# A change to a kernel

A Trainium2 kernel in raw Bass. Each change is traced through the code before it is run; then its result is given, and at the end why.

## The inputs

From the reference program:

~~~python
D_MODEL = 1024
BATCH = 1
SEQ = 256
DEPTH = 1
MIX = D_MODEL // 2
GM_CHUNK = 128
GM_GROUPS = 4
GM_GW = MIX // GM_GROUPS
CONV_WIDTH = 4
LRU_BLOCKS = 8
LRU_BW = MIX // LRU_BLOCKS
LRU_C = 8.0
N_HEADS = 8
HEAD_DIM = MIX // N_HEADS
N_KV = 2
HPG = N_HEADS // N_KV
CMP_LEN = 32
CMP_STRIDE = 16
SLC_LEN = 64
SLC_TOPN = 8
WIN = 512
Q_BLOCK = 128
NSA_Q = N_HEADS * HEAD_DIM
NSA_KV = N_KV * HEAD_DIM
POOL_WINDOWS = (2, 4, 8, 16)
POOL_GROUPS = len(POOL_WINDOWS)
POOL_GW = MIX // POOL_GROUPS
N_BRANCH = 4
N_GROUPS = 4
EXPERTS_PER_GROUP = 4
N_EXPERTS = N_GROUPS * EXPERTS_PER_GROUP
EXPERT_TOPK = 2
D_EXPERT = D_MODEL // 2
EPS = 1e-6
NEG_INF = -1e30
FORCE_SCORE = 1e6
IN_SPLITS = (MIX, MIX, MIX, MIX, NSA_Q, 6 * NSA_KV, 3 * N_HEADS, MIX, N_BRANCH * D_MODEL)
N_IN = sum(IN_SPLITS)
_gather_bg = jax.vmap(jax.vmap(_gather_blocks))
DEPTH_2 = 2
CHUNK = 64
HEAD_DIM_2 = 64
NORM_EPS = 1e-6
D_RWKV = D_MODEL // 2
N_RWKV_HEADS = D_RWKV // HEAD_DIM_2
D_CONV = D_MODEL // 2
def setup_inputs(seed=0):
    out = dict(first_inputs(seed))
    for name, value in second_inputs(seed + 1).items():
        if name != "x":
            out[name + "_2"] = value
    return out
def setup_inputs(seed=0):
    import zlib
    import numpy as np
    out = dict(_drawn_inputs(seed))
    spreads = {}
    factors = {'gm_norm_g': 8.0,
     'gm_b': 2.703,
     'lru_ba': 8.0,
     'lru_bx': 8.0,
     'cmp_pe': 8.0,
     'pool_scale': 2.914,
     'router_b_expert': 4.842,
     'a_lnx_g_2': 4.844,
     'a_lnx_b_2': 3.607,
     'b_ln_g_2': 3.477,
     'b_ln_b_2': 3.665,
     'c_q_norm_g_2': 7.591,
     'c_k_norm_g_2': 8.0,
     'router_b_group': 8.0}
    for name, (base, spread) in spreads.items():
        noise = np.random.default_rng([zlib.crc32(name.encode()), seed]).standard_normal(out[name].shape)
        drawn = base * np.exp(spread * noise) if base else spread * noise
        out[name] = jnp.asarray(drawn.astype(out[name].dtype))
    for name, factor in factors.items():
        out[name] = (out[name] * factor).astype(out[name].dtype)
    return out
~~~

## The kernel

This version passes the check below. Parts that the changes do not touch are left out, as marked.

~~~python
import numpy as np
import concourse.bass as bass
from concourse import mybir
from contextlib import ExitStack
FP32 = mybir.dt.float32
BF16 = mybir.dt.bfloat16
F32R = mybir.dt.float32r
ACT = mybir.ActivationFunctionType
ALU = mybir.AluOpType
AX = mybir.AxisListType
P = 128
D = 1024
T = 256
KD = D // P
MIX = 512
MT = MIX // P
TT = T // P
UNIT = 2048
UC = UNIT // KD
# ... lines 20 to 26 left out
N_CMP = 15
N_FOX = 16
# ... lines 29 to 33 left out
NEG = -1e30
# ... lines 35 to 37 left out
ARENA = 26368
SIDES_2 = ["gu0", "gu1", "kk0", "kk1", "bo0", "bo1", "conv", "ln1", "ln2"] + [f"hs{n}" for n in range(8)] + ["f"]
SCALE = HD ** -0.5
MOE_STEPS = N_EXP * D_EXP // UC
FFN_STEPS = D_FF // UC
def offsets(parts):
    at, table = 0, {}
# ... lines 45 to 93 left out
DIAG_RUNS = [6, 6, 8, 6, 6, 14, 16]
# ... lines 95 to 109 left out
    both = np.stack([g, u], 4).transpose(3, 0, 2, 1, 4, 5).reshape(-1, 2, P, UNIT)
# ... lines 111 to 131 left out
def lay_out(a):
# ... lines 133 to 142 left out
    down = a["moe_w_down"][0].reshape(-1, D)
# ... lines 144 to 146 left out
    ab = column_units(a["a_w_in_2"][0])
# ... lines 148 to 185 left out
def build(nc, x, gains, stream, small_1, cmp_w1, small_2, consts, out):
    n_units = stream.shape[0]
    with ExitStack() as ctx:
# ... lines 189 to 191 left out
        def S(name):
            if name not in sems:
                sems[name] = ctx.enter_context(nc.semaphore("s_" + name))
            return sems[name]
        ring = sb("ring", [P, RING, UNIT])
        con = sb("con", [P, W_C])
        sm1 = sb("sm1", [P, W_1])
        sm2 = sb("sm2", [P, W_2])
        X = sb("X", [P, TT, D])
        G = sb("G", [P, 2, D])
        H = sb("H", [P, KD, T])
        SQ = sb("SQ", [P, KD, T])
        rstd = sb("rstd", [P, T])
        tiny = sb("tiny", [P, 256])
        with nc.sbuf_tensor("arena", [P, ARENA], FP32) as arena:
            pass
# ... lines 208 to 211 left out
        F = sb("F", [P, TT, D])
        with nc.sbuf_tensor("junk", [P, TT, 2 * D], BF16) as junk:
            pass
        sil = sb("sil", [P, TT, UC])
        hid = sb("hid", [P, 2, TT, UC])
        spare = sb("spare", [P, D // 2])
        h_hi, h_lo = h_2[:, 0, :, :], h_2[:, 1, :, :]
        bank = [ctx.enter_context(nc.psum_tensor(f"bank{n}", [P, 512], FP32)) for n in range(8)]
        sums = bank[0:4]
        def C(name):
            a, w = OFF_C[name]
            return con[:, a:a + w]
        def P1(name):
            a, w = OFF_1[name]
            return sm1[:, a:a + w]
# ... lines 227 to 229 left out
        def tiles(ap, n):
            return ap.rearrange("p (m t) -> p m t", m=n)
# ... lines 232 to 275 left out
        route = SQ[:, :, :].rearrange("p k t -> p (k t)")[:, 0:512]
        route_pick = tiles(route[:, 112:144], 2)
        gsum, rt_w2 = route[:, 56:64], route[:, 286:288]
# ... lines 279 to 325 left out
        ss_p, ss_n, rp, rn, ss_t = small(200, 4), small(204, 2), small(206, 2), small(208, 2), small(210, 2)
        rc, qg8, minus_half = small(212, 32), small(104, 1), small(244, 1)
        GROUPS = (["u0", "u1", "v0", "v1", "ga0", "ga1", "re0", "re1", "q0", "q1", "kvc", "ks", "vs", "kks", "kw", "vw", "kkw",
                   "g24", "xd0", "xd1"] + [f"mg{n}" for n in range(16)])
        GI = {name: n for n, name in enumerate(GROUPS)}
        PARTS = ["ks", "kks", "kw", "kkw", "g24"]
        FULL, unit = {}, 0
# ... lines 333 to 339 left out
        for kind, order in (("ab", AB_ORDER), ("c", range(PROJ_C))):
# ... lines 341 to 343 left out
        SIDES = ["gm0", "gm1", "hid_halves", "hid", "kvc2", "wa0", "wa1", "wx0", "wx1", "po0", "po1", "route"] + SIDES_2
        SI = {name: n for n, name in enumerate(SIDES)}
        N_SLOTS = N_HEADS * N_TYPES
        D_UNITS = {"proj": 0, "branch": PROJ_1, "w_out": PROJ_1 + BRANCH, "moe": PROJ_1 + BRANCH + SQUARE}
        at = D_UNITS["moe"] + 3 * MOE_STEPS
# ... lines 349 to 390 left out
        TURN0, HI0, H32, n_turn, n_hi, n_32 = {}, {}, {}, 0, 0, 0
        for name in ("proj", "moe", "ffn0", "ab", "ffn1", "ffn2", "c", "ffn3"):
            TURN0[name], HI0[name], H32[name] = n_turn, n_hi, n_32
            n_turn += STEPS.get(name, -1) + 1
            n_hi += 0 if name == "ab" else 4
            n_32 += 4 if name in ("proj", "moe", "ab", "c") else 0
        NORMS = ["proj", "moe", "ffn0", "ab", "ffn1", "ffn2", "c", "ffn3", "end"]
# ... lines 398 to 404 stand in the diff
        GAIN_POST = {name: len(NORMS) - 1 + n for n, name in enumerate(["ffn0"] + POSTS)}
        def sums_ready(name, t):
            of = SUMS[name][0]
            if t == 0:
                return "sums_0", NB[name]
            return "unit_used", D_UNITS[of] + (3 * STEPS[of] if of in STEPS else SQUARE)
# ... lines 411 to 458 left out
        def _(pool):
            chain = [0]
            def link(ins):
                chain[0] += 1
                ins.then_inc(S("pool_chain"), 1)
                pool.wait_ge(S("pool_chain"), chain[0])
# ... lines 465 to 467 left out
            def post_power(name):
                kind = SUMS[name][1]
# ... lines 470 to 497 left out
            src, dst = win_a, win_b
            for m, w in enumerate(WINDOWS):
# ... lines 500 to 508 left out
                src, dst = dst, src
# ... lines 510 to 528 left out
        def _(act):
            chain = [0]
            def link(ins):
                chain[0] += 1
                ins.then_inc(S("act_chain"), 1)
                act.wait_ge(S("act_chain"), chain[0])
            def evac(name, dst, func, scale=1.0):
# ... lines 536 to 542 left out
                act.activation(dst, src, func, scale=scale).then_inc(S("proj_free"), 1)
            def root_mean(name, scale=1.0 / D, eps=0, width=T):
                act.wait_ge(S("side_full"), SI[name] + 1)
                act.activation(rstd[:, 0:width], bank[7][:, 0:width], ACT.Sqrt, bias=C("eps")[:, eps:eps + 1], scale=scale)\
                   .then_inc(S("side_free"), 1)
            def split(name, n):
                unit = D_UNITS[name] + n
                act.wait_ge(S(f"unit{unit % RING}"), 16 * (unit // RING + 1))
# ... lines 551 to 565 stand in the diff
                        act.activation(junk[:, t, 0:512], sums[2 * t][:, :], ACT.Square, scale=scale,
                                       accum_out=ss_p[:, 2 * t:2 * t + 1]).then_inc(S("ss_p"), 1)
                        act.wait_ge(S("fg"), at + 2 * t + 1)
# ... lines 569 to 576 left out
                    if name in SCALED:
                        pre_sums(name, t)
                        turned_in(name, t)
# ... lines 580 to 585 stand in the diff
                else:
                    act.wait_ge(S("x_new"), 2 * (NB[name] - 1) + t + 1)
                act.activation(SQ[:, 4 * t:4 * t + 4, :] if name == "proj" else tiles(junk[:, t, D:2 * D], 4),
                               tiles(X[:, t, :], 4), ACT.Square, scale=1.0 / 32,
                               accum_out=ss_n[:, t:t + 1]).then_inc(S("ss_n"), 1)
# ... lines 591 to 597 stand in the diff
                    else:
# ... lines 599 to 605 stand in the diff
            for n in range(2):
                evac(f"u{n}", u[:, 2 * n:2 * n + 2, :], gelu)
# ... lines 608 to 630 left out
            def exp(n):
# ... lines 632 to 635 left out
                for t in range(TT):
                    if n % 3 == 0:
                        dst, src = p_cmp[:, t * P:t * P + N_CMP], att_s[:, b, t * 16:t * 16 + N_CMP]
                    else:
                        a, z = (0, P) if t == 0 else (P, 3 * P)
                        dst, src = att_p[n % 3][:, a:z], att_s[:, b, a:z]
# ... lines 642 to 649 left out
            def run_mg(j, half):
# ... lines 651 to 657 left out
                    act.activation(hid_c[:, :, 0:N_CMP], tiles(bank[7][:, 0:32], 2)[:, :, 0:N_CMP], gelu).then_inc(S("side_free"), 1)
# ... lines 659 to 663 left out
                if j in (7, 8, 9, 10):
                    name, dst, bias = (("wa0", th_r, hb_a), ("wa1", th_r, hb_a), ("wx0", th_i, hb_x),
# ... lines 666 to 680 left out
                if j == 13:
                    act.wait_ge(S("log_a"), 1)
                    act.activation(th_i[:, :, :], th_r[:, :, :], ACT.Tanh).then_inc(S("tanh_l"), 1)
                    act.activation(th_r[:, :, :], th_r[:, :, :], ACT.Exp).then_inc(S("decay"), 1)
# ... lines 685 to 687 left out
            def run_slot(n):
                if n < N_SLOTS:
                    exp(n)
                if 2 <= n < N_SLOTS + 2:
# ... lines 692 to 704 stand in the diff
                    if at is not None:
                        split(*at)
                def silu(s, t):
                    if s == 0:
                        act.wait_ge(S("rn"), 2 * NB[name] + t + 1)
                    if t == 0:
                        act.wait_ge(S("gu_0"), GU0[name] + s + 1)
                    else:
                        act.wait_ge(S("unit_used"), D_UNITS[name] + place_A(name, s) + 2)
                    act.activation(sil[:, t, :], bank[4 + t][:, 0:UC], ACT.Silu, scale=rn[:, t:t + 1]).then_inc(S("silu"), 1)
                def hid_in(s, ts):
                    act.wait_ge(S("hid_turned"), TURN0[name] + s + ts.start + 1)
                    tok = slice(P * ts.start, P * ts.stop)
                    act.activation(hid_2[:, s % 2, :, 0, tok], tiles(bank[6][:, :], 2)[:, :, tok], ACT.Copy).then_inc(S("hid_hi"), 1)
# ... lines 719 to 726 stand in the diff
                    hid_in(s - 1, range(0, 2))
                    split_at(3 * s + 3)
# ... lines 729 to 732 left out
                hid_in(last - 1, range(0, 2))
                split_at(3 * last + 3)
                silu(last, 1)
# ... lines 736 to 742 stand in the diff
            act.wait_ge(S("zeroed_2"), 1)
            evac("ab6", pr[:, 12:14, 1:1 + T], ACT.Copy)
# ... lines 745 to 761 left out
                act.activation(gup[:, 2 * n:2 * n + 2, :], tiles(bank[7][:, :], 2), ACT.Copy).then_inc(S("side_free"), 1)
# ... lines 763 to 810 left out
            act.wait_ge(S("side_full"), SI["ln1"] + 1)
            act.activation(e_mean, bank[7][:, 0:T], ACT.Copy, scale=1.0 / MIX).then_inc(S("side_free"), 1)
# ... lines 813 to 816 left out
            for m in range(MT):
                act.activation(H[:, MT + m, :], cacc[:, m, :], ACT.Silu, bias=P2("ln_b")[:, m:m + 1],
# ... lines 819 to 830 stand in the diff
                if n >= 2:
                    act.wait_ge(S("hn_done"), n - 1)
                act.activation(f_rs[:, n % 2, :], bank[7][:, :], ACT.Sqrt, bias=C("eps")[:, 0:1], scale=1.0 / HD)\
                   .then_inc(S("side_free"), 1)
            for n in range(8):
                split_ahead("c", n, C_SPLIT)
                act.wait_ge(S(FULL[f"c{n}"][0]), FULL[f"c{n}"][1])
                if n >= 2:
                    act.wait_ge(S("side_full"), SI[f"hs{n - 2}"] + 1)
                act.activation(f_sq[:, n % 2, :], bank[5 + GI[f"c{n}"] % 2][:, :], ACT.Square).then_inc(S("f_sq"), 1)
# ... lines 841 to 860 left out
            def fox_slot(n):
# ... lines 862 to 870 left out
                if 2 <= n < N_FOX + 2:
# ... lines 872 to 874 left out
                    act.activation(fat_t[:, n % 2, :], bank[2 + n % 2][:, 0:384], ACT.Copy)\
                       .then_inc(S("fpt_free"), 1)
# ... lines 877 to 883 stand in the diff
        @block.vector
        def _(dve):
            chain = [0]
            def link(ins):
                chain[0] += 1
                ins.then_inc(S("dve_chain"), 1)
                dve.wait_ge(S("dve_chain"), chain[0])
            def split(name, n):
                unit = D_UNITS[name] + n
# ... lines 893 to 901 stand in the diff
                if kind in ("add", "first"):
                    done = "x_new" if kind == "add" else "x_moe"
                    halves = [slice(512 * half, 512 * half + 512) for half in range(2)]
                    dve.tensor_tensor(X[:, t, halves[0]], sums[2 * t][:, :], X[:, t, halves[0]], ALU.add).then_inc(S("x_half"), 1)
                    dve.tensor_tensor(X[:, t, halves[1]], sums[2 * t + 1][:, :], X[:, t, halves[1]], ALU.add).then_inc(S(done), 1)
# ... lines 907 to 915 left out
                at = POSTS.index(name)
# ... lines 917 to 927 left out
            def gained(name, t):
                if t == 0:
                    dve.wait_ge(S("gain1"), 16 * (NB[name] + 1))
                if name in SCALED:
                    dve.wait_ge(S("rn"), 2 * NB[name] + t + 1)
                    ins = dve.scalar_tensor_tensor(F[:, t, :], X[:, t, :], rn[:, t:t + 1], G[:, 1, :], ALU.mult, ALU.mult)
                else:
                    ins = dve.tensor_tensor(F[:, t, :], X[:, t, :], G[:, 1, :], ALU.mult)
                ins.then_inc(S("hs"), 1)
# ... lines 937 to 943 stand in the diff
                    dve.tensor_tensor(h_lo[:, ks, tok], src, h_hi[:, ks, tok].bitcast(FP32), ALU.subtract).then_inc(S("h_lo"), 1)
                    if name in WITH_H:
                        dve.tensor_copy(H[:, ks, tok], src).then_inc(S("h_32"), 1)
# ... lines 947 to 1117 left out
            for n in range(4):
                if n == 3:
                    link(dve.tensor_scalar(SQ[:, :, :], SQ[:, :, :], 0.5, None, ALU.mult))
                for half in range(2):
                    unit = 2 * n + half
                    dve.wait_ge(S("unit_used"), D_UNITS["branch"] + unit + 1)
                    for b in range(2):
                        d0 = 4 * half + 2 * b
                        dst = SQ if n == 0 else H
# ... lines 1127 to 1129 left out
                        if n == 3:
                            dve.wait_ge(S("br_free"), 2 * unit + b + 1)
                            dve.scalar_tensor_tensor(SQ[:, d0:d0 + 2, :], H[:, d0:d0 + 2, :], 0.5, SQ[:, d0:d0 + 2, :],
                                                     ALU.mult, ALU.add).then_inc(S("merged"), 1)
# ... lines 1134 to 1201 stand in the diff
                    at = in_order(name, n)
                    if at is not None:
# ... lines 1204 to 1212 stand in the diff
                    tok = slice(P * ts.start, P * ts.stop)
                    dve.tensor_tensor(hid_2[:, s % 2, :, 1, tok], tiles(bank[6][:, :], 2)[:, :, tok],
                                      hid_2[:, s % 2, :, 0, tok].bitcast(FP32), ALU.subtract).then_inc(S("hid_done"), 1)
# ... lines 1216 to 1223 stand in the diff
                    hid_left(s - 1, range(0, 2))
                    split_at(3 * s + 3)
                    hid_made(s, 1)
                    split_at(3 * s + 4)
                    split_at(3 * s + 5)
                hid_made(last, 0)
                hid_left(last - 1, range(0, 2))
                split_at(3 * last + 3)
                hid_made(last, 1)
# ... lines 1233 to 1244 stand in the diff
            gated("ffn0")
            norms("ab")
            def shift(n):
                dve.wait_ge(S("proj_free"), GI[f"ab{n}"] + 1)
# ... lines 1249 to 1396 left out
            ins.then_inc(S("side_free"), 1)
            dve.wait_ge(S("gn_out"), MT)
            link(dve.tensor_tensor(H[:, 0:MT, :], H[:, 0:MT, :], bon[:, :, :], ALU.add))
            dve.tensor_tensor(H[:, 0:MT, :], H[:, 0:MT, :], gup[:, :, :], ALU.mult).then_inc(S("y_rw"), 1)
            dve.wait_ge(S("side_free"), SI["ln1"] + 1)
            dve.tensor_tensor(cacc[:, :, :], cacc[:, :, :], e_mean.unsqueeze(1).to_broadcast([P, MT, T]), ALU.subtract)\
               .then_inc(S("ln_centered"), 1)
            dve.wait_ge(S("side_free"), SI["ln2"] + 1)
# ... lines 1405 to 1416 stand in the diff
                dve.wait_ge(S("side_free"), SI[f"hs{n}"] + 1)
                link(dve.reciprocal(f_rs[:, n % 2, :], f_rs[:, n % 2, :]))
                gain = qg8 if n < 4 else P2("kg")
                dve.wait_ge(S("proj_free"), GI[f"c{n}"] + 1)
# ... lines 1421 to 1452 left out
            def fox_slot(n):
# ... lines 1454 to 1475 left out
                if n >= 4 and n % 2 == 0:
                    p = (n - 4) // 2
                    dve.wait_ge(S("fpv_done"), 2 * (p + 1))
                    dve.wait_ge(S("proj_free"), GI[f"c{12 + p // 2}"] + 1)
                    dve.scalar_tensor_tensor(f_o[:, p, :], f_gate[:, p, :], 1.0, bank[4][:, (p % 2) * T:(p % 2 + 1) * T],
# ... lines 1481 to 1487 stand in the diff
        @block.tensor
        def _(pe):
            def unit_ready(n, count=None):
                pe.wait_ge(S(f"unit{n % RING}"), 16 * (n // RING + 1) if count is None else count)
                return ring[:, n % RING, :].rearrange("p (k n) -> p k n", k=KD)
            def side_begin(name):
                if SI[name]:
                    pe.wait_ge(S("side_free"), SI[name])
                return bank[7]
            def halves(ps, w, x_hi, x_lo, terms):
                for a, (wp, xp) in enumerate(((0, x_hi), (1, x_hi), (0, x_lo))):
                    for k in range(terms):
                        ins = pe.matmul(ps, w(wp, k), xp[:, k, :], start=(a == 0 and k == 0), stop=(a == 2 and k == terms - 1))
                return ins
# ... lines 1502 to 1515 stand in the diff
                return parts(D_UNITS[name] + n, KD)
            def split_channels(ps, name, n):
                w = split_ready(name, n)
# ... lines 1519 to 1524 stand in the diff
                    for a, (wp, x) in enumerate(((0, h_hi), (1, h_hi), (0, h_lo))):
                        for k in range(KD):
                            ins = pe.matmul(ps[:, t * UC:(t + 1) * UC], x[:, k, t * P:(t + 1) * P], w[wp][:, k, :],
                                            start=(a == 0 and k == 0), stop=(a == 2 and k == KD - 1))
                ins.then_inc(S("unit_used"), 1)
            def group_begin(name):
                n = GI[name]
                if n >= 2:
                    pe.wait_ge(S("proj_free"), n - 1)
                return bank[5 + n % 2]
# ... lines 1535 to 1538 left out
            def project_tokens(ps, weights, width):
                for t in range(TT):
                    for k in range(KD):
                        ins = pe.matmul(ps[:, t * width:(t + 1) * width], H[:, k, t * P:(t + 1) * P], weights(k),
                                        start=(k == 0), stop=(k == KD - 1))
                return ins
            def unit_channels(ps, w, halves=(0, 1)):
                for c in halves:
                    ins = project(ps[:, c * T:(c + 1) * T], lambda k: w[:, k, c * P:(c + 1) * P])
                if c == 1:
                    ins.then_inc(S("unit_used"), 1)
# ... lines 1550 to 1671 left out
            def values(n):
                h, kind = n // 3, n % 3
# ... lines 1674 to 1709 left out
            def square(name, src, then):
                def part(t, n):
                    tok, half = slice(t * P, (t + 1) * P), (n % 2) * UC
# ... lines 1713 to 1720 left out
                for n in range(SQUARE):
                    part(1, n).then_inc(S("unit_used"), 1)
                    if n == 1:
# ... lines 1724 to 1735 stand in the diff
                    if s:
                        pe.wait_ge(S("hid_ok"), 2 * (g0 + s - 1) + t + 1)
                    a = place_A(name, s)
                    for j in range(2):
                        w = parts(u0 + a + j, 4)
                        if t == 0:
                            pe.wait_ge(S("w_lo"), n0 + a + j + 1)
                        if s == 0:
                            pe.wait_ge(S("h_lo"), HI0[name] + 2 * t + j + 1)
                        for k in range(4):
                            x_hi, x_lo = (x[:, 4 * j + k, t * P:(t + 1) * P] for x in (h_hi, h_lo))
                            first, end = j == 0 and k == 0, j == 1 and k == 3
                            pe.matmul(bank[4 + t][:, :], x_hi, w[0][:, k, :], start=first, stop=False)
                            pe.matmul(bank[4 + t][:, :], x_hi, w[1][:, k, :], start=False, stop=False)
                            ins = pe.matmul(bank[4 + t][:, :], x_lo, w[0][:, k, :], start=False, stop=end)
                        if t == 1:
                            ins.then_inc(S("unit_used"), 1)
                    if t == 0:
                        ins.then_inc(S("gu_0"), 1)
# ... lines 1755 to 1764 left out
                def down(s, t, f, half):
                    w = parts(u0 + place_D(name, s), 2)
                    x_hi, x_lo = (hid_2[:, s % 2, f, a, t * P:(t + 1) * P] for a in range(2))
                    ps, d = sums[2 * t + half][:, :], slice(512 * half, 512 * half + 512)
                    pe.matmul(ps, x_hi, w[0][:, f, d], start=(s == 0 and f == 0), stop=False)
                    pe.matmul(ps, x_hi, w[1][:, f, d], start=False, stop=False)
                    return pe.matmul(ps, x_lo, w[0][:, f, d], start=False, stop=(s == last and f == 1))
# ... lines 1772 to 1774 left out
                def down_tile(s, t):
                    for f in range(2):
                        for half in range(2):
# ... lines 1778 to 1790 stand in the diff
                        down_tile(s - 1, 1).then_inc(S("unit_used"), 1)
                down_ready(last - 1, range(0, 2))
                turn(last, range(0, 1))
                down_tile(last - 1, 0)
                turn(last, range(1, 2))
                down_ready(last, range(0, 1))
# ... lines 1797 to 1816 stand in the diff
                h = slice(HD * half, HD * half + HD)
                for m in range(MT):
# ... lines 1819 to 1848 left out
            def rank_ones(c):
                tok = slice(c * P, (c + 1) * P)
# ... lines 1851 to 1863 left out
            for c in range(TT):
                tok = slice(c * P, (c + 1) * P)
# ... lines 1866 to 1913 left out
            def conv_run():
# ... lines 1915 to 1918 left out
                for j in range(first, first + DIAG_RUNS[diag_at[0]]):
# ... lines 1920 to 1923 left out
                    last = j + 1 == sum(DIAG_RUNS)
                    ins.then_inc(S("side_full" if last else "diag_used"), 1)
                diag_at[0], diag_at[1] = diag_at[0] + 1, j + 1
            for c in range(TT):
                tok = slice(c * P, (c + 1) * P)
# ... lines 1929 to 1966 left out
            for name, src in (("ln1", cacc), ("ln2", ctmp)):
# ... lines 1968 to 1972 left out
                ins.then_inc(S("side_full"), 1)
            pe.wait_ge(S("y_rw"), 1)
            pe.wait_ge(S("y_conv"), MT)
# ... lines 1976 to 1985 stand in the diff
                    head_sums(f"hs{n - 1}", f_sq[:, (n - 1) % 2, :], "f_sq", n)
# ... lines 1987 to 1989 left out
            project(ps[0:N_FOX, 0:T], lambda k: w_f[:, k, :]).then_inc(S("side_full"), 1)
# ... lines 1991 to 1993 left out
            for n in range(8):
# ... lines 1995 to 1997 left out
                for c in range(2):
                    h = 2 * n + c
                    pick = C("ident")[0:N_FOX, h:h + 1].to_broadcast([N_FOX, P])
# ... lines 2001 to 2053 left out
~~~

## The check

Each version is built for the chip and then run in the instruction-level simulator with its race detector on. The run must end, and the outputs must be finite and agree with the reference within bounds. A version can fail by a data race, a semaphore race, a deadlock, NaN or inf, wrong values, a read of memory that it has not written, or a refusal by the build. The simulator fills memory that was never written with NaN and refuses most reads of bytes that still belong to an earlier tile.

## Change 1, to the kernel above

~~~diff
--- before.py
+++ after.py
@@ -398,7 +398,12 @@
         NB = {name: n for n, name in enumerate(NORMS)}
         SUMS = {"moe": ("w_out", "add"), "ffn0": ("moe", "first"), "ab": ("ffn0", "half"), "ffn1": ("ab_out", "whole"),
                 "ffn2": ("ffn1", "half"), "c": ("ffn2", "half"), "ffn3": ("c_out", "whole"), "end": ("ffn3", "half")}
-        SIDE_BEFORE = {"moe": "po1", "ffn0": "route", "ffn1": "ln2", "ffn3": "f"}
+        SIDE_BEFORE = {"moe": "po1", "ffn0": "route", "ab": "route", "ffn1": "ln2", "c": "ln2", "ffn3": "f"}
+        BY_TILE = ("ab", "c")
+        def turn_bank(name, t, half):
+            return (4, 7)[half] if name in BY_TILE else 4 + 2 * t + half
+        FIRST_SPLIT = {"moe": "moe", "ffn1": "ffn1", "c": "c", "ffn3": "ffn3"}
+        SPLIT_EARLY = {"moe": 2, "ffn1": 2, "c": 1, "ffn3": 2}
         POSTS = [name for name in NORMS if name in SUMS and SUMS[name][1] in ("half", "whole")]
         SCALED = ("proj", "ab", "c")
         WITH_H = ("proj", "moe", "c")
@@ -551,15 +556,14 @@
                 if PREV[unit] is not None:
                     act.wait_ge(S("unit_used"), PREV[unit] + 1)
                 act.activation(w_slot(unit)[:, 0, :], ring[:, unit % RING, :], ACT.Copy).then_inc(S("w_hi"), 1)
-            def split_first(name):
-                for n in range(2):
-                    split(name, n)
             def split_ahead(name, n, units):
                 if n + 2 < units:
                     split(name, n + 2)
             def post_sums(name):
-                kind = SUMS[name][1]
+                kind, of = SUMS[name][1], FIRST_SPLIT.get(name)
                 for t in range(TT):
+                    if of and t < SPLIT_EARLY[name]:
+                        split(of, t)
                     if kind in ("half", "whole"):
                         at, scale = 4 * POSTS.index(name), 1.0 / 16 if kind == "half" else 1.0 / 32
                         act.wait_ge(S(sums_ready(name, t)[0]), sums_ready(name, t)[1])
@@ -580,6 +584,8 @@
                     else:
                         turned_in(name, t)
                         pre_sums(name, t)
+                if of and SPLIT_EARLY[name] < 2:
+                    split(of, 1)
             def pre_sums(name, t):
                 if name == "proj":
                     act.wait_ge(S(("x", "x2")[t]), 16)
@@ -591,7 +597,7 @@
             def turned_in(name, t):
                 tok = slice(t * P, (t + 1) * P)
                 for half in range(2):
-                    ks, src = slice(4 * half, 4 * half + 4), tiles(bank[4 + 2 * t + half][:, :], 4)
+                    ks, src = slice(4 * half, 4 * half + 4), tiles(bank[turn_bank(name, t, half)][:, :], 4)
                     act.wait_ge(S("x_turned"), 4 * NB[name] + 2 * t + half + 1)
                     if name == "ab":
                         act.activation(H[:, ks, tok], src, ACT.Copy).then_inc(S("h_32"), 1)
@@ -599,7 +605,8 @@
                         act.activation(h_hi[:, ks, tok], src, ACT.Copy).then_inc(S("h_hi"), 1)
             for t in range(TT):
                 pre_sums("proj", t)
-            split_first("proj")
+            for n in range(2):
+                split("proj", n)
             for t in range(TT):
                 turned_in("proj", t)
             gelu = ACT.Gelu_apprx_tanh
@@ -692,13 +699,13 @@
                     weights_out(n - 2)
             schedule(run_slot, run_mg)
             act.wait_ge(S("merged"), 4)
-            split_first("moe")
             post_sums("moe")
-            act.wait_ge(S("rt_1"), 1)
-            act.activation(gsum, gsum, ACT.Exp).then_inc(S("rt_e"), 1)
-            act.wait_ge(S("rt_2"), 1)
-            act.activation(rt_w2, rt_w2, ACT.Exp).then_inc(S("rt_e"), 1)
-            def gated(name):
+            def route_exps():
+                act.wait_ge(S("rt_1"), 1)
+                act.activation(gsum, gsum, ACT.Exp).then_inc(S("rt_e"), 1)
+                act.wait_ge(S("rt_2"), 1)
+                act.activation(rt_w2, rt_w2, ACT.Exp).then_inc(S("rt_e"), 1)
+            def gated(name, experts=False):
                 last = STEPS[name] - 1
                 def split_at(n):
                     at = in_order(name, n)
@@ -719,8 +726,12 @@
                 for n in (2, 3):
                     split(name, n)
                 silu(0, 0)
-                split_at(4)
+                if not experts:
+                    split_at(4)
                 silu(0, 1)
+                if experts:
+                    route_exps()
+                    split_at(4)
                 split_at(5)
                 for s in range(1, last):
                     silu(s, 0)
@@ -736,7 +747,7 @@
                 hid_in(last, range(0, 1))
                 split_at(3 * last + 4)
                 hid_in(last, range(1, 2))
-            gated("moe")
+            gated("moe", experts=True)
             post_sums("ffn0")
             gated("ffn0")
             post_sums("ab")
@@ -819,12 +830,10 @@
                                scale=P2("ln_g")[:, m:m + 1]).then_inc(S("y_conv"), 1)
             act.wait_ge(S("y_conv"), MT)
             act.wait_ge(S("y_rw"), 1)
-            split_first("ffn1")
             post_sums("ffn1")
             gated("ffn1")
             post_sums("ffn2")
             gated("ffn2")
-            split_first("c")
             post_sums("c")
             def head_norm(n):
                 act.wait_ge(S("side_full"), SI[f"hs{n}"] + 1)
@@ -877,7 +886,6 @@
             for n in range(N_FOX + 3):
                 fox_slot(n)
             act.wait_ge(S("fo_free"), KD)
-            split_first("ffn3")
             post_sums("ffn3")
             gated("ffn3")
             post_sums("end")
@@ -893,9 +901,6 @@
                 dve.wait_ge(S("w_hi"), SPLIT0[name] + n + 1)
                 dve.tensor_tensor(w_slot(unit)[:, 1, :], ring[:, unit % RING, :], w_slot(unit)[:, 0, :].bitcast(FP32),
                                   ALU.subtract).then_inc(S("w_lo"), 1)
-            def split_first(name):
-                for n in range(2):
-                    split(name, n)
             def sums_in(name, t):
                 kind = SUMS[name][1]
                 dve.wait_ge(S(sums_ready(name, t)[0]), sums_ready(name, t)[1])
@@ -937,7 +942,7 @@
             def turned_in(name, t):
                 tok = slice(t * P, (t + 1) * P)
                 for half in range(2):
-                    ks, src = slice(4 * half, 4 * half + 4), tiles(bank[4 + 2 * t + half][:, :], 4)
+                    ks, src = slice(4 * half, 4 * half + 4), tiles(bank[turn_bank(name, t, half)][:, :], 4)
                     if name == "ab":
                         continue
                     dve.wait_ge(S("h_hi"), HI0[name] + 2 * t + half + 1)
@@ -1134,68 +1139,76 @@
                         elif n:
                             dve.wait_ge(S("br_free"), 2 * unit + b + 1)
                             link(dve.tensor_tensor(SQ[:, d0:d0 + 2, :], SQ[:, d0:d0 + 2, :], H[:, d0:d0 + 2, :], ALU.add))
+            def norms(name):
+                of = FIRST_SPLIT.get(name)
+                for t in range(TT):
+                    if of and t < SPLIT_EARLY[name]:
+                        split(of, t)
+                    sums_in(name, t)
+                    if name != "end":
+                        gained(name, t)
+                        turned_in(name, t)
+                if of and SPLIT_EARLY[name] < 2:
+                    split(of, 1)
             dve.wait_ge(S("merged"), 4)
-            split_first("moe")
-            for t in range(TT):
-                sums_in("moe", t)
-                gained("moe", t)
-                turned_in("moe", t)
-            dve.wait_ge(S("side_full"), SI["route"] + 1)
-            lg = tiles(route[:, 0:40], 2)
-            dve.wait_ge(S("rn"), 2 * NB["moe"] + 2)
-            for t in range(TT):
-                ins = dve.scalar_tensor_tensor(lg[:, t, :], bank[7][:, 20 * t:20 * t + 20], rn[:, t:t + 1], P1("b_route"),
-                                               ALU.mult, ALU.add)
-            ins.then_inc(S("side_free"), 1)
-            dve.wait_ge(S("side_free"), SI["route"] + 1)
-            gl = lg[:, :, 0:4]
-            gmax, ge, gw = route[:, 40:42], route[:, 48:56], route[:, 64:66]
-            one_g, pick, in_g, o1, o2, rest = (tiles(route[:, 80 + 32 * n:80 + 32 * n + w], 2) for n, w in
-                                               enumerate((8, 32, 8, 8, 8, 8)))
-            m1, m2, w1, w2 = route[:, 280:282], route[:, 282:284], route[:, 284:286], rt_w2
-            def bc(x, n):
-                return x.unsqueeze(2).to_broadcast([P, 2, n])
-            def first_of(dst, src, top, tmp):
-                link(dve.tensor_tensor(dst, src, bc(top, 4), ALU.is_equal))
-                for k in range(1, 4):
-                    link(dve.tensor_reduce(tmp, dst[:, :, 0:k], AX.X, ALU.max))
-                    link(dve.tensor_scalar(tmp, tmp, -1.0, 1.0, ALU.mult, ALU.add))
-                    link(dve.tensor_tensor(dst[:, :, k], dst[:, :, k], tmp, ALU.mult))
-            t2 = route[:, 290:292]
-            link(dve.tensor_reduce(gmax, gl, AX.X, ALU.max))
-            link(dve.tensor_tensor(tiles(ge, 2), gl, bc(gmax, 4), ALU.subtract))
-            first_of(one_g, gl, gmax, t2)
-            dve.tensor_copy(gsum, ge).then_inc(S("rt_1"), 1)
-            dve.wait_ge(S("rt_1"), 1)
-            el4 = route[:, 0:40].rearrange("p (t c) -> p t c", t=2)[:, :, 4:20]
-            for t in range(2):
-                e_t = el4[:, t, :].rearrange("p (g e) -> p g e", g=4)
-                link(dve.tensor_tensor(pick[:, t, :].rearrange("p (g e) -> p g e", g=4), e_t,
-                                       one_g[:, t, :].unsqueeze(2).to_broadcast([P, 4, 4]), ALU.mult))
-                link(dve.tensor_reduce(in_g[:, t, :], pick[:, t, :].rearrange("p (g e) -> p e g", g=4), AX.X, ALU.add))
-            link(dve.tensor_reduce(m1, in_g, AX.X, ALU.max))
-            first_of(o1, in_g, m1, t2)
-            link(dve.scalar_tensor_tensor(rest, o1, 2.0 * NEG, in_g, ALU.mult, ALU.add))
-            link(dve.tensor_reduce(m2, rest, AX.X, ALU.max))
-            first_of(o2, rest, m2, t2)
-            dve.tensor_tensor(w2, m2, m1, ALU.subtract).then_inc(S("rt_2"), 1)
-            dve.wait_ge(S("rt_e"), 2)
-            link(dve.tensor_reduce(gw, tiles(gsum, 2), AX.X, ALU.add))
-            link(dve.tensor_scalar(w1, w2, 1.0, None, ALU.add))
-            link(dve.tensor_tensor(w1, w1, gw, ALU.mult))
-            link(dve.reciprocal(w1, w1))
-            link(dve.tensor_tensor(w2, w2, w1, ALU.mult))
-            link(dve.tensor_tensor(o1, o1, bc(w1, 4), ALU.mult))
-            link(dve.tensor_tensor(o2, o2, bc(w2, 4), ALU.mult))
-            link(dve.tensor_tensor(o1, o1, o2, ALU.add))
-            for t in range(2):
-                ins = dve.tensor_tensor(pick[:, t, :].rearrange("p (g e) -> p g e", g=4),
-                                        one_g[:, t, :].unsqueeze(2).to_broadcast([P, 4, 4]),
-                                        o1[:, t, :].unsqueeze(1).to_broadcast([P, 4, 4]), ALU.mult)
-                ins.then_inc(S("combine"), 1)
-            dve.wait_ge(S("combine"), TT)
-            for t in range(TT):
-                link(dve.tensor_scalar(tiles(rc, 2)[:, t, :], pick[:, t, :], rn[:, t:t + 1], None, ALU.mult))
+            norms("moe")
+            def route_all():
+                dve.wait_ge(S("side_full"), SI["route"] + 1)
+                lg = tiles(route[:, 0:40], 2)
+                dve.wait_ge(S("rn"), 2 * NB["moe"] + 2)
+                for t in range(TT):
+                    ins = dve.scalar_tensor_tensor(lg[:, t, :], bank[7][:, 20 * t:20 * t + 20], rn[:, t:t + 1], P1("b_route"),
+                                                   ALU.mult, ALU.add)
+                ins.then_inc(S("side_free"), 1)
+                dve.wait_ge(S("side_free"), SI["route"] + 1)
+                gl = lg[:, :, 0:4]
+                gmax, ge, gw = route[:, 40:42], route[:, 48:56], route[:, 64:66]
+                one_g, pick, in_g, o1, o2, rest = (tiles(route[:, 80 + 32 * n:80 + 32 * n + w], 2) for n, w in
+                                                   enumerate((8, 32, 8, 8, 8, 8)))
+                m1, m2, w1, w2 = route[:, 280:282], route[:, 282:284], route[:, 284:286], rt_w2
+                def bc(x, n):
+                    return x.unsqueeze(2).to_broadcast([P, 2, n])
+                def first_of(dst, src, top, tmp):
+                    link(dve.tensor_tensor(dst, src, bc(top, 4), ALU.is_equal))
+                    for k in range(1, 4):
+                        link(dve.tensor_reduce(tmp, dst[:, :, 0:k], AX.X, ALU.max))
+                        link(dve.tensor_scalar(tmp, tmp, -1.0, 1.0, ALU.mult, ALU.add))
+                        link(dve.tensor_tensor(dst[:, :, k], dst[:, :, k], tmp, ALU.mult))
+                t2 = route[:, 290:292]
+                link(dve.tensor_reduce(gmax, gl, AX.X, ALU.max))
+                link(dve.tensor_tensor(tiles(ge, 2), gl, bc(gmax, 4), ALU.subtract))
+                first_of(one_g, gl, gmax, t2)
+                dve.tensor_copy(gsum, ge).then_inc(S("rt_1"), 1)
+                dve.wait_ge(S("rt_1"), 1)
+                el4 = route[:, 0:40].rearrange("p (t c) -> p t c", t=2)[:, :, 4:20]
+                for t in range(2):
+                    e_t = el4[:, t, :].rearrange("p (g e) -> p g e", g=4)
+                    link(dve.tensor_tensor(pick[:, t, :].rearrange("p (g e) -> p g e", g=4), e_t,
+                                           one_g[:, t, :].unsqueeze(2).to_broadcast([P, 4, 4]), ALU.mult))
+                    link(dve.tensor_reduce(in_g[:, t, :], pick[:, t, :].rearrange("p (g e) -> p e g", g=4), AX.X, ALU.add))
+                link(dve.tensor_reduce(m1, in_g, AX.X, ALU.max))
+                first_of(o1, in_g, m1, t2)
+                link(dve.scalar_tensor_tensor(rest, o1, 2.0 * NEG, in_g, ALU.mult, ALU.add))
+                link(dve.tensor_reduce(m2, rest, AX.X, ALU.max))
+                first_of(o2, rest, m2, t2)
+                dve.tensor_tensor(w2, m2, m1, ALU.subtract).then_inc(S("rt_2"), 1)
+                dve.wait_ge(S("rt_e"), 2)
+                link(dve.tensor_reduce(gw, tiles(gsum, 2), AX.X, ALU.add))
+                link(dve.tensor_scalar(w1, w2, 1.0, None, ALU.add))
+                link(dve.tensor_tensor(w1, w1, gw, ALU.mult))
+                link(dve.reciprocal(w1, w1))
+                link(dve.tensor_tensor(w2, w2, w1, ALU.mult))
+                link(dve.tensor_tensor(o1, o1, bc(w1, 4), ALU.mult))
+                link(dve.tensor_tensor(o2, o2, bc(w2, 4), ALU.mult))
+                link(dve.tensor_tensor(o1, o1, o2, ALU.add))
+                for t in range(2):
+                    ins = dve.tensor_tensor(pick[:, t, :].rearrange("p (g e) -> p g e", g=4),
+                                            one_g[:, t, :].unsqueeze(2).to_broadcast([P, 4, 4]),
+                                            o1[:, t, :].unsqueeze(1).to_broadcast([P, 4, 4]), ALU.mult)
+                    ins.then_inc(S("combine"), 1)
+                dve.wait_ge(S("combine"), TT)
+                for t in range(TT):
+                    link(dve.tensor_scalar(tiles(rc, 2)[:, t, :], pick[:, t, :], rn[:, t:t + 1], None, ALU.mult))
             def gated(name, experts=False):
                 last = STEPS[name] - 1
                 def split_at(n):
@@ -1204,9 +1217,12 @@
                         split(*at)
                 def hid_made(s, t):
                     dve.wait_ge(S("silu"), 2 * (GU0[name] + s) + t + 1)
-                    w = tiles(rc, 2)[:, t, s // 2:s // 2 + 1] if experts else rn[:, t:t + 1]
+                    w = tiles(rc, 2)[:, t, s // 2:s // 2 + 1] if experts and s else rn[:, t:t + 1]
                     dve.scalar_tensor_tensor(hid[:, s % 2, t, :], bank[4 + t][:, UC:2 * UC], w, sil[:, t, :], ALU.mult, ALU.mult)\
                        .then_inc(S("hid_ok"), 1)
+                def hid_combined(t):
+                    dve.tensor_scalar(hid[:, 0, t, :], hid[:, 0, t, :], route_pick[:, t, 0:1], None, ALU.mult)\
+                       .then_inc(S("hid_comb"), 1)
                 def hid_left(s, ts):
                     n = TURN0[name] + s + ts.start + 1
                     dve.wait_ge(S("hid_hi"), n)
@@ -1216,8 +1232,14 @@
                 for n in (2, 3):
                     split(name, n)
                 hid_made(0, 0)
-                split_at(4)
+                if not experts:
+                    split_at(4)
                 hid_made(0, 1)
+                if experts:
+                    route_all()
+                    for t in range(TT):
+                        hid_combined(t)
+                    split_at(4)
                 split_at(5)
                 for s in range(1, last):
                     hid_made(s, 0)
@@ -1233,12 +1255,6 @@
                 hid_left(last, range(0, 1))
                 split_at(3 * last + 4)
                 hid_left(last, range(1, 2))
-            def norms(name):
-                for t in range(TT):
-                    sums_in(name, t)
-                    if name != "end":
-                        gained(name, t)
-                        turned_in(name, t)
             gated("moe", experts=True)
             norms("ffn0")
             dve.wait_ge(S("sm2"), 16)
@@ -1405,12 +1421,10 @@
             link(dve.reciprocal(rstd[:, :], rstd[:, :]))
             dve.tensor_tensor(cacc[:, :, :], cacc[:, :, :], rstd[:, :].unsqueeze(1).to_broadcast([P, MT, T]), ALU.mult)\
                .then_inc(S("ln_scaled"), 1)
-            split_first("ffn1")
             norms("ffn1")
             gated("ffn1")
             norms("ffn2")
             gated("ffn2")
-            split_first("c")
             norms("c")
             link(dve.tensor_scalar(qg8, P2("qg"), SCALE, None, ALU.mult))
             def head_norm(n):
@@ -1481,7 +1495,6 @@
                                              ALU.add, ALU.mult).then_inc(S("fo_free"), 1)
             for n in range(N_FOX + 3):
                 fox_slot(n)
-            split_first("ffn3")
             norms("ffn3")
             gated("ffn3")
             norms("end")
@@ -1502,14 +1515,14 @@
             def parts(unit, wide):
                 return [w_slot(unit)[:, a, :].rearrange("p (k n) -> p k n", k=wide) for a in range(2)]
             def x_turn(name, t):
-                src = F
                 pe.wait_ge(S("hs"), 2 * NB[name] + t + 1)
                 for half in range(2):
-                    if (t, half) == (1, 1) and name in SIDE_BEFORE:
+                    b = turn_bank(name, t, half)
+                    if b == 7 and name in SIDE_BEFORE:
                         pe.wait_ge(S("side_free"), SI[SIDE_BEFORE[name]] + 1)
                     for k in range(4):
                         at = (4 * half + k) * P
-                        ins = pe.transpose(bank[4 + 2 * t + half][:, k * P:(k + 1) * P], src[:, t, at:at + P], C("ident"))
+                        ins = pe.transpose(bank[b][:, k * P:(k + 1) * P], F[:, t, at:at + P], C("ident"))
                     ins.then_inc(S("x_turned"), 1)
             def split_ready(name, n):
                 pe.wait_ge(S("w_lo"), SPLIT0[name] + n + 1)
@@ -1519,6 +1532,12 @@
                 for c in range(2):
                     ins = halves(ps[:, c * T:(c + 1) * T], lambda a, k: w[a][:, k, c * P:(c + 1) * P], h_hi, h_lo, KD)
                 ins.then_inc(S("unit_used"), 1)
+            def split_channels_tile(ps, name, n, t):
+                w, tok = split_ready(name, n), slice(t * P, (t + 1) * P)
+                for c in range(2):
+                    ins = halves(ps[:, c * T + t * P:c * T + (t + 1) * P], lambda a, k: w[a][:, k, c * P:(c + 1) * P],
+                                 h_hi[:, :, tok], h_lo[:, :, tok], KD)
+                return ins
             def split_tokens(ps, name, n):
                 w = split_ready(name, n)
                 for t in range(TT):
@@ -1724,12 +1743,12 @@
                         x_turn(then, 0)
             pe.wait_ge(S("merged"), 4)
             square("w_out", SQ, "moe")
-            x_turn("moe", 1)
-            side_begin("route")
-            w_route = P1("w_route").rearrange("p (k n) -> p k n", k=KD)
-            pe.wait_ge(S("h_32"), 8)
-            project_tokens(bank[7], lambda k: w_route[:, k, :], 20).then_inc(S("side_full"), 1)
-            def gated(name, then):
+            def route_logits():
+                side_begin("route")
+                w_route = P1("w_route").rearrange("p (k n) -> p k n", k=KD)
+                pe.wait_ge(S("h_32"), 8)
+                project_tokens(bank[7], lambda k: w_route[:, k, :], 20).then_inc(S("side_full"), 1)
+            def gated(name, then, experts=False):
                 u0, n0, g0, last = D_UNITS[name], SPLIT0[name], GU0[name], STEPS[name] - 1
                 turns = [TURN0[name]]
                 def gate_up(s, t):
@@ -1778,13 +1797,18 @@
                             ins = down(s, t, f, half)
                     return ins
                 gate_up(0, 0)
-                if name != "moe":
-                    x_turn(name, 1)
+                x_turn(name, 1)
                 gate_up(0, 1)
+                if experts:
+                    route_logits()
                 for s in range(1, last + 1):
                     gate_up(s, 0)
+                    if experts and s == 1:
+                        gate_up(s, 1)
+                        pe.wait_ge(S("hid_comb"), 2)
                     turn(s - 1, range(0, 2))
-                    gate_up(s, 1)
+                    if not experts or s > 1:
+                        gate_up(s, 1)
                     if s < last:
                         down_ready(s - 1, range(0, 2))
                         down_tile(s - 1, 0)
@@ -1797,20 +1821,30 @@
                 down_tile(last, 0).then_inc(S("sums_0"), 1)
                 down_tile(last - 1, 1).then_inc(S("unit_used"), 1)
                 down_ready(last, range(1, 2))
-                for half in range(2):
-                    down(last, 1, 0, half)
+                down_tile(last, 1).then_inc(S("unit_used"), 1)
                 if then != "end":
                     x_turn(then, 0)
-                down(last, 1, 1, 0)
-                down(last, 1, 1, 1).then_inc(S("unit_used"), 1)
-            gated("moe", "ffn0")
+            gated("moe", "ffn0", experts=True)
             gated("ffn0", "ab")
+            def ab_unit(n):
+                unit_channels(group_begin(f"ab{n}"), unit_ready(FULL[f"ab{n}"][1] - 1))
+            def ab_unit_tile(n, t):
+                tok = slice(t * P, (t + 1) * P)
+                w, ps = unit_ready(FULL[f"ab{n}"][1] - 1), bank[5 + GI[f"ab{n}"] % 2]
+                for c in range(2):
+                    for k in range(KD):
+                        ins = pe.matmul(ps[:, c * T + t * P:c * T + (t + 1) * P], w[:, k, c * P:(c + 1) * P], H[:, k, tok],
+                                        start=(k == 0), stop=(k == KD - 1))
+                return ins
+            pe.wait_ge(S("h_32"), H32["ab"] + 2)
+            for n in (6, 0):
+                group_begin(f"ab{n}")
+                ab_unit_tile(n, 0)
             x_turn("ab", 1)
             pe.wait_ge(S("h_32"), H32["ab"] + 4)
-            def ab_unit(n):
-                unit_channels(group_begin(f"ab{n}"), unit_ready(FULL[f"ab{n}"][1] - 1))
-            for n in (6, 0, 1):
-                ab_unit(n)
+            for n in (6, 0):
+                ab_unit_tile(n, 1).then_inc(S("unit_used"), 1)
+            ab_unit(1)
             pe.wait_ge(S("sm2"), 16)
             pe.wait_ge(S("lora_in"), 1)
             for half in range(2):
@@ -1976,10 +2010,16 @@
             square("ab_out", H, "ffn1")
             gated("ffn1", "ffn2")
             gated("ffn2", "c")
+            pe.wait_ge(S("h_lo"), HI0["c"] + 2)
+            for n in range(2):
+                split_channels_tile(group_begin(f"c{n}"), "c", n, 0)
             x_turn("c", 1)
             pe.wait_ge(S("h_lo"), HI0["c"] + 4)
             for n in range(8):
-                split_channels(group_begin(f"c{n}"), "c", n)
+                if n < 2:
+                    split_channels_tile(bank[5 + GI[f"c{n}"] % 2], "c", n, 1).then_inc(S("unit_used"), 1)
+                else:
+                    split_channels(group_begin(f"c{n}"), "c", n)
                 if n == 1:
                     pe.wait_ge(S("h_32"), H32["c"] + 4)
                 if n:
~~~

### Trace

1. Hunks in order.
 - Tables: `SIDE_BEFORE` gains ab and c. `turn_bank` sends ab/c turns to banks 4 and 7 for both tiles; `FIRST_SPLIT` and `SPLIT_EARLY` are new, with c at 1.
 - ACT `split_first` is removed, and `post_sums` now issues the first two splits.
 - ACT and DVE `turned_in` take their bank from `turn_bank`. The proj splits are inlined.
 - ACT: `route_exps` moves inside `gated("moe")`, between `silu(0, 1)` and `split_at(4)`.
 - DVE: `norms` issues splits; `route_all` moves inside gated; `hid_made` at s=0 uses `rn`; `hid_combined` and semaphore `hid_comb` are new.
 - PE: `x_turn` uses `turn_bank`; `split_channels_tile` is new; route logits come after `gate_up(0, 1)`; `gate_up(1, 1)` precedes `turn(0)` for experts; the last down tile is undivided; ab6, ab0, c0 and c1 run tile by tile.

2. `hid_combined`: does `route_pick` name the right bytes? `route_pick` is `route[:, 112:144]`; in `route_all`, `pick` is number 1 of the list, 80 + 32 = 112, width 32. It is written before `dve.wait_ge(S("combine"), TT)`. The scalar `[:, t, 0:1]` is a legal [P, 1] operand for expert 0. `rc` holds pick times `rn`, and step 0 uses `rn` first and pick second, so the product is the same. For s=1, s // 2 = 0 reads `rc`, already written. The values agree.

3. Same-engine read after write on `hid[:, 0, t, :]`: the Trainium skill's Vector page says DRAIN does not make this safe without a semaphore or an intervening op. Between `hid_made(0, 1)` and `hid_combined(0)` stands all of `route_all`, whose linked instructions wait on later completions of the strict FIFO Vector engine. Closed.

4. PE in the first moe steps: `turn(0)` must read the combined hid. `pe.wait_ge(S("hid_comb"), 2)` stands before it. `gate_up(1, 1)` waits `hid_ok` for the second increment of step 0, made before `route_all`. Units 2 and 3 were split before `silu(0, 0)`. DVE reaches `route_all` after both `hid_made`; its `side_full` comes from `route_logits`, after `gate_up(0, 1)`. ACT's `route_exps` follows `silu(0, 1)`. No cycle here. `unit_used` increments still come in the order 0, 1, 2, 3, then the down unit.

5. Is bank 4 free for `gate_up(0, 0)` of moe? `x_turn("moe", 0)` fills banks 4 and 5. DVE reads bank 4 for `h_lo` (increment 5, as `HI0["moe"]` = 4), then again in `dve.tensor_copy(H[:, ks, tok], src)`, because moe is in `WITH_H`. `gate_up(0, 0)` at j=0 waits `h_lo` ≥ 5 and writes bank 4. The earlier text passed `pe.wait_ge(S("h_32"), 8)` first; that wait now stands in `route_logits`, after both step-0 calls. So no printed wait requires the bank 4 copy to end first. By issue order, two square parts (n = 2, 3) of 256-wide fp32 matmuls lie between the turn and the write, so the copy may well be finished by then; if `h_lo` is already 6 when PE arrives, the in-order Vector engine has passed the copy. This is a possible race, dependent on schedule.

6. Bank 5 at `gate_up(0, 1)`: its first wait there is `h_lo` ≥ 7, after both tile-0 copies. Banks 6 and 7 hold tile 1. The `h_32` wait of 8 in `route_logits` covers bank 7 before logits overwrite it, and bank 6 before `turn(0)`.

7. ab: the tile-0 turn uses banks 4 and 7. PE waits `H32["ab"] + 2`, then writes only token columns 0:128 of ab6 and ab0. `x_turn("ab", 1)` reuses banks 4 and 7 after ACT's two tile-0 copies. Each column range is a complete sequential accumulation, so a later `start` clears bits that no open group needs; data stay. `unit_used` rises once per unit, at tile 1. No cycle: `ab` has no entry in `FIRST_SPLIT`, and its units are read from the ring.

8. c: which splits must exist before the tile-0 products? PE runs:
 - `pe.wait_ge(S("h_lo"), HI0["c"] + 2)`
 - `for n in range(2): split_channels_tile(..., "c", n, 0)`
 - `x_turn("c", 1)`
 
 `split_channels_tile` calls `split_ready`, which is `pe.wait_ge(S("w_lo"), SPLIT0[name] + n + 1)`. For n=0 that is SPLIT0 + 1; for n=1 it is SPLIT0 + 2.

9. Who increments `w_lo` to SPLIT0["c"] + 2? DVE `norms("c")`: at t=0, 0 < 1, so `split("c", 0)` gives SPLIT0 + 1. At t=1, 1 < 1 is false. Only after the loop does `if of and SPLIT_EARLY[name] < 2: split(of, 1)` run. Inside t=1 DVE executes `turned_in("c", 1)`, which waits `h_hi` ≥ HI0 + 3 (2·1 + 0 + 1).

10. Who gives that `h_hi`? ACT `turned_in("c", 1)`, after `act.wait_ge(S("x_turned"), 4 * NB[name] + 3)`. Its own `split(of, 1)` also stands after its loop. The third `x_turned` increment for c comes from PE `x_turn("c", 1)`, behind the n=1 product of step 8. The cycle is PE (w_lo + 2) → DVE `split("c", 1)` → `h_hi` + 3 → ACT → `x_turned` + 3 → PE.

11. Could another `w_lo` increment fill it? The `ffn2` splits precede SPLIT0["c"] on this cumulative count, and later c splits come after `norms("c")` in DVE order. Before the change, PE issued `x_turn("c", 1)` before any c product, and both splits came before the sums. The old order had no cycle; the new one closes on every schedule.

12. Other first splits: moe, ffn1 and ffn3 have 2, so split 1 comes at the head of t=1. `gate_up(0, 0)` at j=1 needs it before PE reaches `x_turn(name, 1)`. DVE's `sums_in` for t=1 stands after that split, and ACT issues its split before its t=1 waits. These orders do not close a cycle. The undivided last `down_tile(last, 1)` precedes `x_turn(then, 0)`, which waits only on tile-0 `hs`, fed by `sums_0`; it completes.

13. Weighing: the bank 4 access in step 5 is possible but schedule-dependent, and could be reported earlier as a race. The c cycle in steps 8 to 11 is certain: all three engines stop before the second c unit. The forecast is a hang, with the data race as the main alternative.

Verdict before the run: it deadlocks (chance of passing: 3 in 100).

### Result

The version failed with a data race.

~~~text
PsumBankConflict: PSUM bank conflict (core 0): PE WRITE(bank4) and the earlier DVE READ(bank4) both use PSUM bank 4, partitions 0-31, and nothing orders them: the earlier instruction is DVE instruction #323 and engine PE is only synchronized with DVE instructions through #322.
Prior Instruction I-3662 : DVE TensorCopy out=[dt.float32@H_set:[[2048, 128], [256, 4], [1, 128]]] in=[dt.float32@bank4_set:[[512, 128], [1, 512]]]  update:S[s_h_32]++1
Current Instruction I-7359 :  PE Matmult wait:S[s_h_lo]>=5 out=[dt.float32@bank4_set:[[512, 128], [1, 512]]] in=[dt.float32r@w_a_set:[[12288, 128], [1, 512]], dt.float32r@h_2_set:[[4096, 128], [1, 128]]] start_tensor_calc=True stop_tensor_calc=False tile_size=(128, 128) tile_position=(0, 0) 
~~~

## Trying a fix

Step 5 found it: the PE write is `gate_up(0, 0)`, released by `s_h_lo`>=5 at DVE #322; #323 is the bank 4 `tensor_copy` that raises `s_h_32`. PE needs its count, `H32["moe"] + 1`. The separate c cycle of steps 8 to 11 is mended too.

~~~diff
--- before.py
+++ after.py
@@ -404,5 +404,5 @@
             return (4, 7)[half] if name in BY_TILE else 4 + 2 * t + half
         FIRST_SPLIT = {"moe": "moe", "ffn1": "ffn1", "c": "c", "ffn3": "ffn3"}
-        SPLIT_EARLY = {"moe": 2, "ffn1": 2, "c": 1, "ffn3": 2}
+        SPLIT_EARLY = {"moe": 2, "ffn1": 2, "c": 2, "ffn3": 2}
         POSTS = [name for name in NORMS if name in SUMS and SUMS[name][1] in ("half", "whole")]
         SCALED = ("proj", "ab", "c")
@@ -1797,4 +1797,6 @@
                             ins = down(s, t, f, half)
                     return ins
+                if name in WITH_H:
+                    pe.wait_ge(S("h_32"), H32[name] + 1)
                 gate_up(0, 0)
                 x_turn(name, 1)
~~~

The wait for 5 on `h_32` puts the bank 4 write behind the copy, which needs only the tile-0 turn already issued. With c at 2, both engines split unit 1 before their tile-1 turn waits, and ffn2's last `unit_used` precedes `x_turn("c", 0)`, so the cycle opens. Left-out slot tables and later code behind the first fault remain the risk; a pass is likely. Chance of passing: 80 in 100.

The patched version passed the check.

The passing run confirms both edits together, on the simulator and not on a chip; neither was tested alone. The `h_32` wait cures the race at the bank 4 write and orders only that copy before it, an overlap that could not stay. Setting c to 2 gives up its late second split, so the `SPLIT_EARLY[name] < 2` tails are never taken. The `hs` wait already protects bank 7 in `x_turn("c", 1)`.

## Why change 1 failed

Before the change, `x_turn("moe", 1)` stood before `gated`. Its `hs` wait for tile 1 came from an instruction behind the copy, and `pe.wait_ge(S("h_32"), 8)` followed. The change moved both behind `gate_up(0, 0)`.

The deciding rule is in the message and the Trainium skill's PSUM page: a PE write and a DVE read of one bank and quadrant must be ordered. On a chip an overlap raises a collision and spoils the read, and an earlier write would corrupt `H`. Whether timing makes them meet was not run.

The trace in hindsight. Step 13 went wrong. Step 5 had the exact pair, yet step 13 called it "possible but schedule-dependent" and put the c cycle first. It assumed that the race shows only if the accesses meet in time. The detector asks which instructions the waits cover, so step 5's remark that the copy may be finished closes nothing. The last sentence of step 5, "dependent on schedule", is wrong for the check in the same way: the missing order is there on every schedule. PE and DVE also pass moe long before c, which the printed order of calls shows.

Step 5 also named only the lost `h_32` wait; the `hs` wait of `x_turn("moe", 1)` had protected the copy too.

Step 12 is also false where it says that `x_turn(then, 0)` waits only on tile-0 `hs`. For ab and c, `turn_bank` gives bank 7 at tile 0, half 1, so that call also waits `side_free` for `route` or `ln2`. Those increments come earlier in the program, so its conclusion that the call completes still holds.

The cycle of steps 8 to 11 stands in the printed code, but no run showed it, as the race came first. The patched version does not have it.

To carry over. When a wait or a transpose is moved behind a matmul that reuses a PSUM bank, list every access that another engine makes to that bank in the same quadrants, and check that the remaining waits cover the last one on each engine, here DVE's copy after the `h_lo` subtract. Rank a missing order by where it is met in the program, not by how likely the overlap looks.
